# A change to a kernel

A Trainium2 kernel in raw Bass. Each change is traced through the code before it is run; then its result is given, and at the end why.

## The inputs

From the reference program:

~~~python
D_MODEL = 1024
BATCH = 1
SEQ = 512
DEPTH = 1
DEC_BATCH = 1
DEC_SEQ = 256
PAST_LEN = 128
D_MIX = D_MODEL
ATTN_WIDTH = D_MIX // 2
POOL_WIDTH = D_MIX - ATTN_WIDTH
V_HEAD_DIM = 128
MLA_HEADS = ATTN_WIDTH // V_HEAD_DIM
QK_NOPE_DIM = 128
QK_ROPE_DIM = 64
QK_DIM = QK_NOPE_DIM + QK_ROPE_DIM
Q_LORA_RANK = 384
KV_LORA_RANK = 256
ROPE_THETA = 10000.0
Q_BLOCK = 128
POOL_WINDOWS = (2, 4, 8, 16)
N_POOL_GROUPS = len(POOL_WINDOWS)
POOL_CH = POOL_WIDTH // N_POOL_GROUPS
IN_WIDTH = Q_LORA_RANK + KV_LORA_RANK + QK_ROPE_DIM + POOL_WIDTH
N_GROUPS = 4
EXPERTS_PER_GROUP = 8
N_EXPERTS = N_GROUPS * EXPERTS_PER_GROUP
TOP_K = 2
EXPERT_HIDDEN = 256
EPS = 1e-6
kernel_name = "hymba_mla_pool_hmoe_encoder"
_drawn_inputs = setup_inputs
def setup_inputs(seed: int = 0) -> dict:
    key = jax.random.key(seed)
    ks = jax.random.split(key, 22)
    f32 = jnp.float32
    def nrm(k, shape, fan_in):
        return jax.random.normal(k, shape, f32) * (fan_in ** -0.5)
    def gain(k, shape):
        return 1.0 + 0.1 * jax.random.normal(k, shape, f32)
    return {
        "x_prompt": jax.random.normal(ks[0], (BATCH, SEQ, D_MODEL), f32),
        "x_sample": jax.random.normal(ks[1], (DEC_BATCH, DEC_SEQ, D_MODEL), f32),
        "g_attn_norm": gain(ks[2], (DEPTH, D_MODEL)),
        "w_in": nrm(ks[3], (DEPTH, D_MODEL, IN_WIDTH), D_MODEL),
        "g_q_lat": gain(ks[4], (DEPTH, Q_LORA_RANK)),
        "g_kv_lat": gain(ks[5], (DEPTH, KV_LORA_RANK)),
        "w_uq": nrm(ks[6], (DEPTH, Q_LORA_RANK, MLA_HEADS * QK_DIM), Q_LORA_RANK),
        "w_ukv": nrm(ks[7], (DEPTH, KV_LORA_RANK, MLA_HEADS * (QK_NOPE_DIM + V_HEAD_DIM)), KV_LORA_RANK),
        "g_q_head": gain(ks[8], (DEPTH, QK_DIM)),
        "g_k_head": gain(ks[9], (DEPTH, QK_DIM)),
        "w_pool": nrm(ks[10], (DEPTH, N_POOL_GROUPS, POOL_CH, POOL_CH), POOL_CH),
        "pool_scale": gain(ks[11], (DEPTH, POOL_WIDTH)),
        "w_out": nrm(ks[12], (DEPTH, D_MIX, D_MODEL), D_MIX),
        "g_ffn_norm": gain(ks[13], (DEPTH, D_MODEL)),
        "w_group_router": nrm(ks[14], (DEPTH, D_MODEL, N_GROUPS), D_MODEL),
        "b_group_router": 0.01 * jax.random.normal(ks[15], (DEPTH, N_GROUPS), f32),
        "w_expert_router": nrm(ks[16], (DEPTH, D_MODEL, N_EXPERTS), D_MODEL),
        "b_expert_router": 0.01 * jax.random.normal(ks[17], (DEPTH, N_EXPERTS), f32),
        "w_gate": nrm(ks[18], (DEPTH, N_EXPERTS, D_MODEL, EXPERT_HIDDEN), D_MODEL),
        "w_up": nrm(ks[19], (DEPTH, N_EXPERTS, D_MODEL, EXPERT_HIDDEN), D_MODEL),
        "w_down": nrm(ks[20], (DEPTH, N_EXPERTS, EXPERT_HIDDEN, D_MODEL), EXPERT_HIDDEN),
    }
def setup_inputs(seed=0):
    import zlib
    import numpy as np
    out = dict(_drawn_inputs(seed))
    spreads = {}
    factors = {'g_q_lat': 3.152,
     'g_q_head': 3.731,
     'g_k_head': 3.481,
     'b_group_router': 46.914,
     'b_expert_router': 4.928}
    for name, (base, spread) in spreads.items():
        noise = np.random.default_rng([zlib.crc32(name.encode()), seed]).standard_normal(out[name].shape)
        drawn = base * np.exp(spread * noise) if base else spread * noise
        out[name] = __import__('jax').numpy.asarray(drawn.astype(out[name].dtype))
    for name, factor in factors.items():
        out[name] = (out[name] * factor).astype(out[name].dtype)
    return out
~~~

## The kernel

This version passes the check below. Parts that the changes do not touch are left out, as marked.

~~~python
from contextlib import ExitStack
import numpy as np
import concourse.bass as bass
from concourse import mybir
from concourse.alu_op_type import AluOpType as ALU
F32 = mybir.dt.float32
F32R = mybir.dt.float32r
BF16 = mybir.dt.bfloat16
I32 = mybir.dt.int32
U32 = mybir.dt.uint32
ACT = mybir.ActivationFunctionType
AX = mybir.AxisListType
P = 128
D = 1024
KD = D // P
SEQS = (512, 256)
T = sum(SEQS)
NT = T // P
FIRST = (0, SEQS[0] // P)
TILES = tuple(s // P for s in SEQS)
H = 4
DN, DR, DV = 128, 64, 128
DQK = DN + DR
RQ, RKV = 384, 256
KQ, KKV = RQ // P, RKV // P
NU = 512
NG, GC = 4, 128
# ... lines 28 to 31 left out
EG, EPG = 4, 8
E = EG * EPG
FH = 256
LANE = 64
PAIRS = E // 2
PASSES = T // LANE
# ... lines 38 to 40 left out
SCALE = float(DQK) ** -0.5
BIG = 1e30
C_ID, C_LTRI, C_IOTA = 0, P, 2 * P
# ... lines 44 to 46 left out
def host_constants():
# ... lines 48 to 56 left out
    rope = np.concatenate([cos, sin, cos, sin], -1).astype(np.float32)
# ... lines 58 to 68 left out
        for kind in range(3):
# ... lines 70 to 73 left out
    tokens = (np.arange(P)[:, None] + P * np.arange(NT)[None, :]).astype(np.int32)
    slots = np.broadcast_to((T + np.arange(2 * LANE))[None, :, None], (PASSES, 2 * LANE, PAIRS))
    slots = np.ascontiguousarray(slots.reshape(-1, 1).astype(np.int32))
    zeros = np.zeros((P, D), np.float32)
# ... lines 78 to 84 stand in the diff
        def sem(name):
            return ctx.enter_context(nc.semaphore(name))
        def region(size, *groups):
            got = []
            for group in groups:
                with ExitStack() as one:
                    used = 0
                    for name, shape, dt in group:
                        got.append(one.enter_context(nc.sbuf_tensor(name, shape, dt)))
                        used += (int(np.prod(shape[1:])) * (2 if dt == BF16 else 4) + 31) // 32 * 32
                    assert used <= size, (group[0][0], used, size)
            hold = group[0][0] + "_region"
# ... lines 97 to 110 stand in the diff
            W_BYTES,
            [("expert_w1", [P, 2, 3, 2 * D], F32)],
# ... lines 113 to 115 left out
        (qT, kT, w_in_hi, o_hi, pool_hi, w_out_hi, pool_lo0, w2, xT, s_act, hid, hT) = region(
            2 * H * T * 4 + KD * IN_W * 4,
            [("qT", [P, H, T], F32), ("kT", [P, H, T], F32), ("w_in_hi", [P, KD, IN_W], F32R)],
            [("o_hi", [P, H, T], F32R), ("pool_hi", [P, NG, T], F32R), ("w_out_hi", [P, KD, D], F32R),
# ... lines 120 to 134 stand in the diff
            [("w_uq_hi", [P, KQ, H * DQK], F32R), ("w_ukv_sb", [P, KKV, H * (DN + DV)], F32),
             ("x_sb", [P, 2, D], F32), ("aT_hi", [P, KD, P], F32R),
# ... lines 137 to 154 left out
        V_ATTN, V_Q, V_KV, V_NOPE, V_POOL = 0, KD, KD + KQ, KD + KQ + KKV, KD + KQ + KKV + 2
        ps = ctx.enter_context(nc.psum_tensor("ps", [P, 8, 512], F32))
        ident = consts[:, C_ID:C_ID + P]
# ... lines 158 to 162 left out
        gains_in, setup_dram = sem("gains_in"), sem("setup_dram")
# ... lines 164 to 167 left out
        x_res_in, g_ffn_in = sem("x_res_in"), sem("g_ffn_in")
# ... lines 169 to 185 left out
        s_ready, row_max, neg_max, exp_done, recip_done, p_done, p_tr = (
            sem(n) for n in ("s_ready", "row_max", "neg_max", "exp_done", "recip_done", "p_done", "p_tr"))
# ... lines 188 to 194 stand in the diff
        wts_done, val_done, slot_a_done, slot_b_done, slot_mm = (
# ... lines 196 to 202 stand in the diff
                self.o = o
                self.gathered = [sem(f"{prefix}gathered{b}") for b in range(3 if o == 0 else 1)]
                self.x_tr, self.x_act, self.x_dve = sem(prefix + "x_tr"), sem(prefix + "x_act"), sem(prefix + "x_dve")
                self.gu_mm, self.silu_done = sem(prefix + "gu_mm"), sem(prefix + "silu_done")
                self.gate_done, self.hid_done = sem(prefix + "gate_done"), sem(prefix + "hid_done")
                self.h_tr, self.hT_done, self.y_mm = sem(prefix + "h_tr"), sem(prefix + "hT_done"), sem(prefix + "y_mm")
                self.y_act, self.y_dve, self.added = sem(prefix + "y_act"), sem(prefix + "y_dve"), sem(prefix + "added")
        main, over = PassSignals("main_", 0), PassSignals("more_", 1)
# ... lines 211 to 222 left out
        def load_pair(sp, j, b, parts=range(6)):
            for n in parts:
                what, lane = n // 2, n % 2
                if n >= 3:
                    sp.wait_ge(part_in[n - 3], 16 * (j + 1))
                elif not (isinstance(j, int) and j == 0):
                    sp.wait_ge(part_in[n + 3], 16 * j)
                name, k = ("w_gate", "w_up", "w_down")[what], 2 if what == 2 else KD
                src = a[name][0, bass.ds(PAIRS * lane + j, 1)].rearrange("e (p k) f -> p (e k f)", k=k)
                sp.dma_start(weights[b][:, lane, what, :], src).then_inc(part_in[n], 16)
# ... lines 233 to 261 left out
        def pT_copy(eng, m, u):
# ... lines 263 to 267 left out
            dst = pT[:, u, 0:TILES[s], qt * P:(qt + 1) * P]
            src = ps[:, 4 + u, 0:SEQS[s]].rearrange("p (c t) -> p c t", c=TILES[s])
# ... lines 270 to 276 left out
        def o_copy(eng, m, u):
            eng.wait_ge(pv_done, 2 * last_of_head.index(m) + u + 1)
            place, n, h = o_place(m)
            if u == 0:
                eng.activation(o_hi[:, h, place], ps[:, 6, 0:n], ACT.Copy).then_inc(o_act, 1)
            else:
                eng.tensor_copy(o_hi[:, h + 1, place], ps[:, 7, 0:n]).then_inc(o_dve, 1)
        def o_split(dve, m):
            g = last_of_head.index(m)
            place, n, h = o_place(m)
            for u, high_done in ((1, o_dve), (0, o_act)):
# ... lines 288 to 294 stand in the diff
            def load_x(i):
# ... lines 296 to 299 left out
                sp.dma_start(w_in_raw[:, k, :], a["w_in"][0, k * P:(k + 1) * P, :]).then_inc(w_row_in[k], 16)
# ... lines 301 to 313 stand in the diff
                small += [(g_rope[:, 2 * n, :], g.partition_broadcast(P)),
                          (g_rope[:, 2 * n + 1, 0:half], g[:, half:DR].partition_broadcast(P)),
                          (g_rope[:, 2 * n + 1, half:DR], g[:, 0:half].partition_broadcast(P))]
            with nc.allow_non_contiguous_dma(reason="a few hundred short rows"):
# ... lines 318 to 326 stand in the diff
                load_x(i)
# ... lines 328 to 337 left out
            for k in range(KD):
                if k >= 3:
                    sp.wait_ge(w_out_lo_done, k - 2)
# ... lines 341 to 379 stand in the diff
            sp.reg_mov(more, 0)
            def refill(j, b):
                todo = sp.value_load(counts_i[0:1, 3, bass.ds(j - 3, 1)], min_val=0, max_val=PASSES - 1)
                sp.reg_add(more, more, todo)
                passes = sp.snap(more)
                def used(kind):
                    sp.wait_ge(kind(main), j - 2)
                    sp.wait_ge(kind(over), passes)
# ... lines 388 to 397 left out
        def _(pe):
            def x_transposes(i):
# ... lines 400 to 403 left out
                for k in range(KD):
                    mm = pe.transpose(ps[:, k // 4, (k % 4) * P:(k % 4 + 1) * P], x_sb[:, i % 2, k * P:(k + 1) * P], ident)
                    if k % 4 == 3:
                        mm.then_inc(x_tr, 1)
            def split_product(dst, ks, l_hi, l_lo, r_hi, r_lo, first=True, last=True, lo_ready=None):
# ... lines 409 to 413 left out
                for k in ks:
                    mm = pe.matmul(dst, l_lo(k), r_hi(k), start=False, stop=(last and k == ks[-1]))
# ... lines 416 to 605 left out
            def out_part(i, n, pool_part):
# ... lines 607 to 616 left out
                mm = split_product(dst, range(H, KD), lambda k: pool_hi[:, k - H, t],
# ... lines 618 to 620 left out
            def h_transposes(i, half):
# ... lines 622 to 624 left out
                for k in range(4):
                    c = half * 512 + k * P
                    mm = pe.transpose(ps[:, 4, k * P:(k + 1) * P], h_sb[:, i % 2, c:c + P], ident)
                mm.then_inc(a2_tr, 1)
            def logits(i, half):
# ... lines 630 to 635 left out
                for k in range(4 * half, 4 * half + 4):
                    mm = pe.matmul(ps[:, 7, 0:EG + E], a2T[:, k, :], w_router[:, k, :], start=(k == 0), stop=(k == KD - 1))
                if half == 1:
                    mm.then_inc(lg_mm, 1)
            def ranks(i):
                pe.wait_ge(mask_done, i + 1)
                if i >= 1:
                    pe.wait_ge(pos_done, i)
                pe.matmul(ps[:, 6, 0:E], ones_bf, m_sum[:, 0, :], start=True, stop=False)
# ... lines 645 to 653 stand in the diff
                out_part(i, 0, False)
# ... lines 655 to 672 left out
            slots(NT - 1)
            pe.wait_ge(pos_done, NT)
            pe.matmul(ps[:, 6, 128:128 + E], ones_bf, m_sum[:, 0, :], start=True, stop=True).then_inc(total_mm, 1)
            pe.wait_ge(counts_done, 1)
# ... lines 677 to 684 stand in the diff
                pe.wait_ge(q.x_dve, n + 1)
                for g in range(2):
                    if q is main:
                        for lane in range(2):
                            pe.wait_ge(part_in[2 * g + lane], 16 * (n + 1))
                    for k in range(KD):
                        for lane in range(2):
                            r = slice(lane * LANE, (lane + 1) * LANE)
                            mm = pe.matmul(ps[r, 2, g * FH:(g + 1) * FH], xT[:, q.o, k, r], w_gu(b, lane, k, g),
                                           start=(k == 0), stop=(k == KD - 1))
                mm.then_inc(q.gu_mm, 1)
            def hidden_transposes(q, n):
                pe.wait_ge(q.hid_done, n + 1)
                for k in range(2):
                    mm = pe.transpose(ps[:, 3, k * P:(k + 1) * P], hid[:, q.o, k, :], ident)
                mm.then_inc(q.h_tr, 1)
            def down(q, b, n):
                pe.wait_ge(q.hT_done, n + 1)
                for half in range(2):
                    for k in range(2):
                        for lane in range(2):
                            r = slice(lane * LANE, (lane + 1) * LANE)
                            mm = pe.matmul(ps[r, 4 + half, :], hT[:, q.o, k, r], w_dn(b, lane, k, half),
# ... lines 708 to 733 left out
        def _(act):
# ... lines 735 to 767 left out
            for i in range(NT):
                S = stats[:, i, :]
# ... lines 770 to 814 left out
            for m, (s, hp, qt) in enumerate(units):
                n = SEQS[s]
                for u in range(2):
# ... lines 818 to 821 left out
                    act.activation(p_sb[:, w % 4, 0:n], ps[:, 2 * (m % 2) + u, 0:n], ACT.Exp, bias=a_stat[:, w % 4, 1:2],
                                   scale=SCALE, accum_out=a_stat[:, w % 4, 2:3]).then_inc(exp_done, 1)
# ... lines 824 to 848 left out
            def square_h(i, half):
                act.wait_ge(h_done, 2 * i + half + 1)
                if i >= 1:
                    act.wait_ge(h_rstd, i)
                act.activation(h_junk[:, half * 512:(half + 1) * 512], h_sb[:, i % 2, half * 512:(half + 1) * 512], ACT.Square,
                               scale=1.0 / 32.0, accum_out=route_f[:, 400 + half:401 + half]).then_inc(h_sq, 1)
            def hT_out(i, half):
                act.wait_ge(a2_tr, 2 * i + half + 1)
                if i >= 1:
# ... lines 858 to 877 stand in the diff
                    route_exps(i - 1)
                hT_out(i, 0)
# ... lines 880 to 918 stand in the diff
            run_pairs(act, pair)
        @block.vector
        def _(dve):
            steps = {"rope": 0, "route": 0}
            def link(kind, signal, ins):
                steps[kind] += 1
                ins.then_inc(signal, 1)
                dve.wait_ge(signal, steps[kind])
# ... lines 927 to 957 left out
                link("rope", rope_step, dve.tensor_tensor(t[:, 1, :, half:DR], x[:, :, 0:half], hi, ALU.mult))
# ... lines 959 to 969 left out
            for i in range(NT):
                S = stats[:, i, :]
                pt = i - FIRST[0 if i < FIRST[1] else 1]
                cT_copy(i)
                if i == 0:
# ... lines 975 to 979 left out
                    dve.wait_ge(gains_in, 16 * N_GAINS)
                    for n in range(4):
# ... lines 982 to 987 stand in the diff
                    aT_low(i + 1)
                if i >= 1:
                    dve.wait_ge(r_tr, i)
                    dve.tensor_copy(rT[:, :, (i - 1) * P:i * P], ps[:, 7, :].rearrange("p (n t) -> p n t", n=4)).then_inc(rT_done, 1)
                dve.wait_ge(q_sq, i + 1)
                dve.tensor_reduce(S[:, 12:16], junk[:, 0:H * DQK].rearrange("t (h w) -> t h w", h=H), AX.X, ALU.add).then_inc(q_ss, 1)
# ... lines 994 to 1060 left out
                                             scalar=gains[:, V_POOL + g:V_POOL + g + 1], in1=pool_hi[:, g, place].bitcast(F32),
                                             op0=ALU.mult, op1=ALU.subtract).then_inc(mix_done, 1)
# ... lines 1063 to 1087 stand in the diff
                dve.wait_ge(lg_mm, i + 1)
                dve.wait_ge(h_rstd, i + 1)
# ... lines 1090 to 1107 left out
                step(dve.max(RF[:, 144:152], RF[:, 192:192 + E]))
                dve.tensor_tensor(RF[:, 178:179], RF[:, 145:146], RF[:, 144:145], ALU.subtract).then_inc(exp_in, 1)
                step(dve.max_index(route_u[:, 8:16], RF[:, 144:152], RF[:, 192:192 + E]))
                step(dve.tensor_copy(RF[:, 182:184], route_u[:, 8:10]))
# ... lines 1112 to 1118 stand in the diff
                dve.tensor_scalar(RF[:, 188:189], RF[:, 182:183], float(PAIRS), float(LANE), ALU.is_ge, ALU.mult)
                step(dve.tensor_scalar(RF[:, 189:190], RF[:, 182:183], float(PAIRS), float(LANE * PAIRS - PAIRS), ALU.is_ge, ALU.mult))
            def route_weights(i):
# ... lines 1122 to 1134 stand in the diff
                dve.wait_ge(mask_done, i + 1)
                rank = ps[:, 6, 0:E]
                for c in range(2):
                    ins = dve.tensor_tensor_reduce(out=RF[:, 320 + E * c:320 + E * (c + 1)], in0=RF[:, 224 + E * c:224 + E * (c + 1)],
# ... lines 1139 to 1150 left out
            def table_place(i):
# ... lines 1152 to 1160 left out
                dve.tensor_tensor(m_sum[:, 0, :], m_sum[:, 0, :], m_sum[:, 1, :], ALU.add).then_inc(pos_done, 1)
            for i in range(NT):
# ... lines 1163 to 1166 left out
                residual(i, 1)
                if i >= 1:
# ... lines 1169 to 1176 stand in the diff
            table_place(NT - 1)
            dve.wait_ge(slot_mm, NT)
            for lane in range(2):
                r = slice(lane * LANE, (lane + 1) * LANE)
                dve.tensor_scalar(idx_all[r, 0:PAIRS], ps[r, 5, PAIRS * lane:PAIRS * (lane + 1)], spare_row[r], None,
                                  ALU.add).then_inc(idx_done, 1)
# ... lines 1183 to 1189 stand in the diff
            c = RF[0:1, 224:224 + E]
            link("route", route_step, dve.tensor_copy(c, ps[0:1, 6, 128:128 + E]))
# ... lines 1192 to 1195 left out
            dve.tensor_scalar(counts_i[0:1, 3, :], counts_i[0:1, 0, :], 6, None, ALU.arith_shift_right).then_inc(counts_done, 1)
            dve.wait_ge(counts_done, 1)
            dve.wait_ge(idx_done, 5)
# ... lines 1199 to 1216 stand in the diff
                dve.wait_ge(q.h_tr, n + 1)
                dve.tensor_copy(hT[:, q.o, :, :], ps[:, 3, 0:FH].rearrange("p (k t) -> p k t", k=2)).then_inc(q.hT_done, 1)
            def y_copy(q, n, buf):
                dve.wait_ge(q.y_mm, n + 1)
                y_free(dve, q, n)
                dve.tensor_copy(y_sb[:, buf, 512:1024], ps[:, 5, :]).then_inc(q.y_dve, 1)
# ... lines 1223 to 1243 left out
        def _(pool):
            steps = [0]
            def step(ins):
# ... lines 1247 to 1252 stand in the diff
            def x_part(i):
                S = stats[:, i, :]
# ... lines 1255 to 1259 left out
            for i in range(NT):
                S = stats[:, i, :]
# ... lines 1262 to 1280 left out
            for k in range(KD):
                pool.wait_ge(w_out_hi_done, k + 1)
# ... lines 1283 to 1288 stand in the diff
                    pool.indirect_dma_start(
                        out=slot_table, out_offset=bass.IndirectOffsetOnAxis(ap=idx_pos[:, i, c:c + 1], axis=0),
                        in_=tok_ids[:, i:i + 1], in_offset=None).then_inc(slots_stored, 16)
            def h_part(i):
                pool.wait_ge(h_sq, 2 * (i + 1))
                step(pool.tensor_scalar(route_f[:, 402:403], route_f[:, 400:401], EPS, route_f[:, 401:402], ALU.add, ALU.add))
                pool.tensor_tensor(route_f[:, 404 + i:405 + i], route_f[:, 402:403], neg_half[:, 0:1], ALU.pow).then_inc(h_rstd, 1)
            for i in range(NT):
# ... lines 1297 to 1312 stand in the diff
            def more_gathers():
                gather(more_rows[:, :], table, idx_now[:, 6:7], over.gathered[0])
                gather(more_gate[:, :], gate_table, idx_now[:, 6:7], over.gathered[0])
# ... lines 1316 to 1319 left out
            def set_idx(col, j):
                pool.tensor_copy(idx_now[:, col:col + 1], idx_all[:, bass.ds(j, 1)]).then_inc(idx_set, 1)
            def gather_pair(j, b, count):
                set_idx(b, j)
                ready((idx_set, count))
# ... lines 1325 to 1331 stand in the diff
                    pool.dma_start(idx_now[:, 6:7], src[bass.ds(p, 1), :, bass.ds(j, 1)].rearrange("a s c -> (a s) c")).then_inc(over_idx_in, 16)
# ... lines 1333 to 1336 left out
            def first_more_gather(j):
                todo = pool.value_load(counts_i[0:1, 3, bass.ds(j, 1)], min_val=0, max_val=PASSES - 1)
                with pool.If(todo > 0):
                    pool.tensor_copy(idx_now[:, 6:7], idx_more[:, bass.ds(j, 1)]).then_inc(more_set, 1)
# ... lines 1341 to 1351 left out
            def pair(j, i, b, last):
# ... lines 1353 to 1372 left out
                if not last:
                    first_more_gather(j + 1)
            def add_count(j):
# ... lines 1376 to 1381 stand in the diff
            pool.wait_ge(counts_done, 1)
            pool.wait_ge(gates_stored, 16 * NT)
# ... lines 1384 to 1386 left out
            pool.wait_ge(main.added, 16 * PAIRS)
            pool.wait_ge(main.gathered[PAIRS % 3], 16 * (PAIRS // 3 + 1))
# ... lines 1389 to 1407 left out
~~~

## The check

Each version is built for the chip and then run in the instruction-level simulator with its race detector on. The run must end, and the outputs must be finite and agree with the reference within bounds. A version can fail by a data race, a semaphore race, a deadlock, NaN or inf, wrong values, a read of memory that it has not written, or a refusal by the build. The simulator fills memory that was never written with NaN and refuses most reads of bytes that still belong to an earlier tile.

## Change 1, to the kernel above

~~~diff
--- before.py
+++ after.py
@@ -78,7 +78,7 @@
     return {"consts": c, "rope": rope, "band": band.reshape(P, -1), "tokens": tokens, "slots": slots, "zeros": zeros}
 def build(nc, a, out):
     table = nc.dram_tensor("token_rows", [T, D], F32, kind="Internal").ap()
-    gate_table = nc.dram_tensor("token_gates", [T, E], F32, kind="Internal").ap()
+    gate_table = nc.dram_tensor("token_gates", [T, E + 1], F32, kind="Internal").ap()
     slot_table = nc.dram_tensor("slot_tokens", [PASSES * BLOCK, 1], I32, kind="Internal").ap()
     ctx = ExitStack()
     with ctx:
@@ -97,14 +97,15 @@
             ctx.enter_context(nc.sbuf_tensor(hold, [P, size // 4], F32))
             return got
         (consts, bf_consts, gains, tok_ids, neg_half, idx_pos, counts_i, m_sum, w_router, g_router,
-         idx_all, idx_more, idx_now, gate_all, gate, gate_rows) = region(
-            4448,
+         idx_all, idx_more, idx_now, gate_all, gate, gate_rows, g_x) = region(
+            4608,
             [("consts_sb", [P, C_W], F32), ("bf_consts", [P, 2, P], BF16), ("gains", [P, N_VEC], F32),
              ("tok_ids", [P, NT], I32), ("neg_half", [P, 8], F32),
              ("idx_pos", [P, NT, 2], I32), ("counts_i", [1, 4, PAIRS], I32), ("m_sum", [P, 2, E], BF16),
              ("w_router", [P, KD, EG + E], F32), ("g_router", [P, KD], F32),
              ("idx_all", [P, PAIRS + 1], I32), ("idx_more", [P, PAIRS], I32), ("idx_now", [P, 7], I32),
-             ("gate_all", [P, PAIRS], F32), ("gate", [P, 4], F32), ("gate_rows", [P, 2, E], F32)])
+             ("gate_all", [P, PAIRS, 2], F32), ("gate", [P, 4, 2], F32), ("gate_rows", [P, 2, E + 1], F32),
+             ("g_x", [P, KD], F32)])
         ATT_FLOATS = 12 * 512 + 2 * T + NG * 3 * BANDW + NG * GC + 16
         W_BYTES = 2 * (2 * KD * FH + 2 * D) * 4
         (w1, w_in_raw, w_uq_raw, w_in_lo, w_uq_lo, q_x, w_out_lo, o_lo, w_out_raw0) = region(
@@ -120,15 +121,15 @@
              ("pool_lo0", [P, 2, T], F32R)],
             [("expert_w2", [P, 2, 3, 2 * D], F32), ("xT", [P, 2, KD, P], F32), ("s_act", [P, 2, FH], F32),
              ("hid", [P, 2, 2, P], F32), ("hT", [P, 2, 2, P], F32)])
-        (rT, v_sb, u_sb, x_res, h_sb, rows, a2T, g_ffn, route_f, route_u, route_i, h_junk, r_bias, slot_a, slot_b,
+        (rT, v_sb, u_sb, x_res, h_sb, a2T, route_f, route_u, route_i, h_junk, r_bias, slot_a, slot_b,
          g_rows, more_rows, more_gate, y_sb) = region(
             3 * H * T * 4,
             [("rT", [P, 4, T], F32), ("v_sb", [P, NT, H * DV], F32), ("u_sb", [P, NT, NU], F32)],
-            [("x_res", [P, D], F32), ("h_sb", [P, 2, D], F32), ("rows", [P, 2, D], F32),
-             ("a2T", [P, KD, P], F32), ("g_ffn", [P, D], F32), ("route_f", [P, 420], F32),
+            [("x_res", [P, D], F32), ("h_sb", [P, 2, D], F32),
+             ("a2T", [P, KD, P], F32), ("route_f", [P, 420], F32),
              ("route_u", [P, 24], U32), ("route_i", [P, 2, 2], I32), ("h_junk", [P, D], F32), ("r_bias", [P, EG + E], F32),
-             ("slot_a", [P, 2, P], F32), ("slot_b", [P, 2, 2 * E], F32)],
-            [("g_rows", [P, 3, D], F32), ("more_rows", [P, D], F32), ("more_gate", [P, E], F32), ("y_sb", [P, 4, D], F32)])
+             ("slot_a", [P, 2, P], F32), ("slot_b", [P, 2, 3, E], F32)],
+            [("g_rows", [P, 3, D], F32), ("more_rows", [P, D], F32), ("more_gate", [P, E + 1], F32), ("y_sb", [P, 4, D], F32)])
         (w_uq_hi, w_ukv, x_sb, aT_hi, aT_lo, cn, cT_hi, cT_lo, cT_kv, junk, q_n, q_r, k_n, k_raw, k_r, rope_t, rope_k,
          rope_tab, stats, p_sb, pT, dT, band, w_pool, a_stat, w_out_raw1, w_out_raw2, _, pool_lo2, w0) = region(
             57472,
@@ -188,7 +189,7 @@
         pT_act, pT_dve = sem("pT_act"), sem("pT_dve")
         pv_done, o_act, o_dve, o_lo_done = sem("pv_done"), sem("o_act"), sem("o_dve"), sem("o_lo_done")
         d_mm, dT_done, mix_mm, mix_done = sem("d_mm"), sem("dT_done"), sem("mix_mm"), sem("mix_done")
-        o_mm, h_done, h_sq, h_rstd, a2_done = (sem(n) for n in ("o_mm", "h_done", "h_sq", "h_rstd", "a2_done"))
+        o_mm, h_done, h_sq, h_rstd = (sem(n) for n in ("o_mm", "h_done", "h_sq", "h_rstd"))
         a2_tr, a2T_done, lg_mm, lg_bias = (sem(n) for n in ("a2_tr", "a2T_done", "lg_mm", "lg_bias"))
         route_step, route_exp, exp_in = (sem(n) for n in ("route_step", "route_exp", "exp_in"))
         mask_done, rank_mm, pos_done, gates_done = (sem(n) for n in ("mask_done", "rank_mm", "pos_done", "gates_done"))
@@ -196,7 +197,7 @@
             sem(n) for n in ("wts_done", "val_done", "slot_a_done", "slot_b_done", "slot_mm"))
         h_stored, rows_stored, gates_stored, slots_stored = (
             sem(n) for n in ("h_stored", "rows_stored", "gates_stored", "slots_stored"))
-        total_mm, counts_done, last_scaled = sem("total_mm"), sem("counts_done"), sem("last_scaled")
+        total_mm, counts_done, router_in = sem("total_mm"), sem("counts_done"), sem("router_in")
         idx_done, idx_rest_in, idx_set = sem("idx_done"), sem("idx_rest_in"), sem("idx_set")
         class PassSignals:
             def __init__(self, prefix, o):
@@ -288,7 +289,8 @@
                 dve.wait_ge(high_done, g + 1)
                 dve.tensor_tensor(o_lo[:, h + u, place], ps[:, 6 + u, 0:n], o_hi[:, h + u, place].bitcast(F32),
                                   ALU.subtract).then_inc(o_lo_done, 1)
-        N_GAINS = 11
+        N_GAINS = 7
+        N_ROUTER = 5
         block = ctx.enter_context(nc.Block())
         @block.sync
         def _(sp):
@@ -301,13 +303,7 @@
             load_x(1)
             sp.dma_start(w_uq_raw[:, :, :], a["w_uq"][0].rearrange("(k p) n -> p k n", k=KQ)).then_inc(w_uq_in, 16)
             sp.dma_start(w_ukv[:, :, :], a["w_ukv"][0].rearrange("(k p) n -> p k n", k=KKV)).then_inc(w_ukv_in, 16)
-            small = [
-                (rope_tab[:, :, :, :].rearrange("p n t r -> p (n t r)"), a["rope"]),
-                (tok_ids[:, :], a["tokens"]),
-                (w_router[:, :, 0:EG], a["w_group_router"][0].rearrange("(k p) n -> p k n", k=KD)),
-                (w_router[:, :, EG:], a["w_expert_router"][0].rearrange("(k p) n -> p k n", k=KD)),
-                (g_router[:, :], a["g_ffn_norm"][0].rearrange("(k p) -> p k", k=KD)),
-            ]
+            small = [(rope_tab[:, :, :, :].rearrange("p n t r -> p (n t r)"), a["rope"])]
             half = DR // 2
             for n, name in enumerate(("g_q_head", "g_k_head")):
                 g = a[name][0:1, DN:DQK]
@@ -318,9 +314,6 @@
                 for dst, src in small:
                     sp.dma_start(dst, src).then_inc(gains_in, 16)
             assert len(small) == N_GAINS
-            sp.dma_start(slot_table.rearrange("(a b) c -> a (b c)", a=P),
-                         a["slots"].rearrange("(a b) c -> a (b c)", a=P)).then_inc(setup_dram, 16)
-            sp.dma_start(out[T:T + P, :], a["zeros"]).then_inc(setup_dram, 16)
             for i in range(2, NT):
                 sp.wait_ge(x_sq, i - 1)
                 sp.wait_ge(x_tr, 2 * (i - 1))
@@ -341,39 +334,18 @@
                 sp.dma_start(w_out_raw[k % 3][:, :], a["w_out"][0, k * P:(k + 1) * P, :]).then_inc(w_row_in[k], 16)
             sp.wait_ge(d_mm, NG)
             sp.dma_start(x_res[:, :], x_dram(0)).then_inc(x_res_in, 16)
-            sp.dma_start(g_ffn[:, :], a["g_ffn_norm"].partition_broadcast(P)).then_inc(g_ffn_in, 16)
             sp.dma_start(r_bias[:, 0:EG], a["b_group_router"].partition_broadcast(P)).then_inc(g_ffn_in, 16)
             sp.dma_start(r_bias[:, EG:], a["b_expert_router"].partition_broadcast(P)).then_inc(g_ffn_in, 16)
             sp.wait_ge(mix_mm, NG)
             sp.wait_ge(dT_done, 2 * NG)
             sp.wait_ge(w_out_lo_done, KD)
             load_pair(sp, 0, 0)
-            def store_rows(i):
-                sp.wait_ge(a2_done, i + 1)
-                if i >= 1:
-                    sp.wait_ge(rows_stored, 16 * i)
-                sp.dma_start(table[i * P:(i + 1) * P, :], rows[:, i % 2, :]).then_inc(rows_stored, 16)
-            def store_gates(i):
-                sp.wait_ge(gates_done, i + 1)
-                if i >= 1:
-                    sp.wait_ge(gates_stored, 16 * i)
-                sp.dma_start(gate_table[i * P:(i + 1) * P, :], gate_rows[:, i % 2, :]).then_inc(gates_stored, 16)
             for i in range(NT):
                 sp.wait_ge(h_done, 2 * (i + 1))
                 sp.dma_start(out[i * P:(i + 1) * P, :], h_sb[:, i % 2, :]).then_inc(h_stored, 16)
                 if i + 1 < NT:
                     sp.dma_start(x_res[:, :], x_dram(i + 1)).then_inc(x_res_in, 16)
-                else:
-                    load_pair(sp, 1, 1, range(2))
-                if i >= 1:
-                    store_rows(i - 1)
-                if i >= 2:
-                    store_gates(i - 2)
-            store_rows(NT - 1)
-            store_gates(NT - 2)
-            load_pair(sp, 1, 1, range(2, 4))
-            store_gates(NT - 1)
-            load_pair(sp, 1, 1, range(4, 6))
+            load_pair(sp, 1, 1)
             load_pair(sp, 2, 2)
             sp.wait_ge(counts_done, 1)
             more = sp.alloc_register("more_total")
@@ -645,9 +617,9 @@
                 pe.matmul(ps[:, 6, 0:E], ltri_bf, m_sum[:, 1, :], start=False, stop=True).then_inc(rank_mm, 1)
             def slots(i):
                 pe.wait_ge(slot_a_done, i + 1)
-                pe.wait_ge(slot_b_done, 2 * (i + 1))
+                pe.wait_ge(slot_b_done, 3 * (i + 1))
                 for c in range(2):
-                    mm = pe.matmul(ps[:, 5, 0:2 * E], slot_a[:, c, :], slot_b[:, c, :], start=(i == 0 and c == 0),
+                    mm = pe.matmul(ps[:, 5, 0:3 * E], slot_a[:, c, :], slot_b[:, c, :, :].rearrange("t n e -> t (n e)"), start=(i == 0 and c == 0),
                                    stop=(i == NT - 1 and c == 1))
                 mm.then_inc(slot_mm, 1)
             for i in range(NT):
@@ -677,8 +649,9 @@
             def gather_transposes(q, src, landed, uses):
                 pe.wait_ge(landed, 16 * uses)
                 banks = 0 if q is main else 6
+                blocks = src.rearrange("t (p k) -> t k p", k=KD)
                 for k in range(KD):
-                    mm = pe.transpose(ps[:, banks + k // 4, (k % 4) * P:(k % 4 + 1) * P], src[:, k * P:(k + 1) * P], ident)
+                    mm = pe.transpose(ps[:, banks + k // 4, (k % 4) * P:(k % 4 + 1) * P], blocks[:, k, :], ident)
                 mm.then_inc(q.x_tr, 1)
             def gate_up(q, b, n):
                 pe.wait_ge(q.x_act, n + 1)
@@ -858,20 +831,30 @@
                     act.wait_ge(lg_mm, i)
                 act.activation(a2T[:, 4 * half:4 * half + 4, :], ps[:, 4, :].rearrange("p (k t) -> p k t", k=4),
                                ACT.Copy).then_inc(a2T_done, 1)
+            def store_row(i):
+                if i >= 1:
+                    act.wait_ge(rows_stored, 16 * i)
+                act.dma_start(table[i * P:(i + 1) * P, :], h_sb[:, i % 2, :]).then_inc(rows_stored, 16)
+            def store_gates(i):
+                act.wait_ge(gates_done, i + 1)
+                if i >= 1:
+                    act.wait_ge(gates_stored, 16 * i)
+                act.dma_start(gate_table[i * P:(i + 1) * P, :], gate_rows[:, i % 2, :]).then_inc(gates_stored, 16)
+            def slot_part(i, n, col):
+                for c in range(2):
+                    ins = act.activation(slot_b[:, c, n, :], route_f[:, 224 + E * c:224 + E * (c + 1)], ACT.Copy,
+                                         scale=route_f[:, col(c):col(c) + 1])
+                ins.then_inc(slot_b_done, 1)
             def slot_gates(i):
+                act.wait_ge(mask_done, i + 1)
+                if i >= 1:
+                    act.wait_ge(slot_mm, i)
+                slot_part(i, 2, lambda c: 404 + i)
                 act.wait_ge(wts_done, i + 1)
-                if i >= 1:
-                    act.wait_ge(slot_mm, i)
-                for c in range(2):
-                    ins = act.activation(slot_b[:, c, E:2 * E], route_f[:, 224 + E * c:224 + E * (c + 1)], ACT.Copy,
-                                         scale=route_f[:, 185 + c:186 + c])
-                ins.then_inc(slot_b_done, 1)
+                slot_part(i, 1, lambda c: 410 + c)
             def slot_values(i):
                 act.wait_ge(val_done, i + 1)
-                for c in range(2):
-                    ins = act.activation(slot_b[:, c, 0:E], route_f[:, 224 + E * c:224 + E * (c + 1)], ACT.Copy,
-                                         scale=route_f[:, 396 + c:397 + c])
-                ins.then_inc(slot_b_done, 1)
+                slot_part(i, 0, lambda c: 396 + c)
             for i in range(NT):
                 square_h(i, 0)
                 if i >= 1:
@@ -880,39 +863,40 @@
                 if i >= 1:
                     slot_gates(i - 1)
                 square_h(i, 1)
+                store_row(i)
                 hT_out(i, 1)
                 if i >= 1:
                     slot_values(i - 1)
+                    store_gates(i - 1)
             last = NT - 1
-            act.wait_ge(h_rstd, NT)
-            act.wait_ge(h_sq, 2 * NT)
-            act.activation(h_junk[:, :].rearrange("t (k p) -> t p k", k=KD),
-                           h_sb[:, last % 2, :].rearrange("t (p k) -> t p k", k=KD), ACT.Copy,
-                           scale=route_f[:, 404 + last:405 + last]).then_inc(last_scaled, 1)
             route_exps(last)
             slot_gates(last)
             slot_values(last)
+            store_gates(last)
             act.wait_ge(counts_done, 1)
             def x_copy(q, n):
                 act.wait_ge(q.x_tr, n + 1)
                 bank = 0 if q is main else 6
-                act.activation(xT[:, q.o, 0:4, :], ps[:, bank, :].rearrange("p (k t) -> p k t", k=4), ACT.Copy).then_inc(q.x_act, 1)
-            def silu(q, n):
+                for k in range(4):
+                    ins = act.activation(xT[:, q.o, k, :], ps[:, bank, k * P:(k + 1) * P], ACT.Copy, scale=g_x[:, k:k + 1])
+                ins.then_inc(q.x_act, 1)
+            def silu(q, n, g):
                 act.wait_ge(q.gu_mm, n + 1)
-                act.activation(s_act[:, q.o, :], ps[:, 2, 0:FH], ACT.Silu).then_inc(q.silu_done, 1)
+                act.wait_ge(q.gate_done, (n + 1) if q is main else 3 * (n + 1))
+                act.activation(s_act[:, q.o, :], ps[:, 2, 0:FH], ACT.Silu, scale=gate[:, g, 1:2]).then_inc(q.silu_done, 1)
             def y_copy(q, n, buf):
                 act.wait_ge(q.y_mm, n + 1)
                 y_free(act, q, n)
                 act.activation(y_sb[:, buf, 0:512], ps[:, 4, :], ACT.Copy).then_inc(q.y_act, 1)
             more_passes = passes_counter(act)
             def pair(j, i, b, last):
-                silu(main, j)
+                silu(main, j, b)
                 if not last:
                     x_copy(main, j + 1)
                 y_copy(main, j, b)
                 def again(n, p):
                     x_copy(over, n)
-                    silu(over, n)
+                    silu(over, n, 3)
                     y_copy(over, n, 3)
                 more_passes(j, again)
             x_copy(main, 0)
@@ -982,6 +966,8 @@
                         dve.tensor_tensor(rope_tab[:, n, :, :], rope_tab[:, n, :, :],
                                           g_rope[:, n, :].unsqueeze(1).to_broadcast([P, 4, DR]), ALU.mult).then_inc(tables_set, 1)
                     dve.wait_ge(tables_set, 4)
+                if i == 1:
+                    dve.wait_ge(router_in, 16 * N_ROUTER)
                     dve.tensor_tensor(w_router[:, :, :], w_router[:, :, :],
                                       g_router[:, :].unsqueeze(2).to_broadcast([P, KD, EG + E]), ALU.mult).then_inc(tables_set, 1)
                 if 1 <= i < NT - 1:
@@ -1063,25 +1049,18 @@
             RF = route_f
             dve.wait_ge(d_mm, NG)
             dve.memset(RF[:, 128:136], -3e38).then_inc(bf_set, 1)
-            dve.wait_ge(g_ffn_in, 48)
+            dve.wait_ge(g_ffn_in, 32)
             def residual(i, n):
                 if n == 0:
                     dve.wait_ge(x_res_in, 16 * (i + 1))
                     if i >= 2:
                         dve.wait_ge(h_stored, 16 * (i - 1))
-                        dve.wait_ge(a2_done, i - 1)
+                        dve.wait_ge(rows_stored, 16 * (i - 1))
                         dve.wait_ge(h_sq, 2 * (i - 1))
                         dve.wait_ge(a2_tr, 2 * (i - 1))
                 dve.wait_ge(o_mm, 2 * i + n + 1)
                 dve.tensor_tensor(h_sb[:, i % 2, n * 512:(n + 1) * 512], ps[:, 2 * (i % 2) + n, :], x_res[:, n * 512:(n + 1) * 512],
                                   ALU.add).then_inc(h_done, 1)
-            def second_norm(i):
-                dve.wait_ge(h_rstd, i + 1)
-                if i >= 2:
-                    dve.wait_ge(rows_stored, 16 * (i - 1))
-                dve.scalar_tensor_tensor(out=rows[:, i % 2, 0:D].rearrange("t (k p) -> t p k", k=KD),
-                                         in0=h_sb[:, i % 2, :].rearrange("t (p k) -> t p k", k=KD), scalar=route_f[:, 404 + i:405 + i],
-                                         in1=g_ffn[:, :].rearrange("t (p k) -> t p k", k=KD), op0=ALU.mult, op1=ALU.mult).then_inc(a2_done, 1)
             def step(ins):
                 link("route", route_step, ins)
             def route(i):
@@ -1112,7 +1091,7 @@
                 if i >= 1:
                     dve.wait_ge(rank_mm, i)
                     dve.wait_ge(pos_done, i)
-                    dve.wait_ge(slot_b_done, 2 * i)
+                    dve.wait_ge(slot_b_done, 3 * i)
                 dve.tensor_scalar(RF[:, 224:224 + E], iota, RF[:, 182:183], None, ALU.is_equal)
                 step(dve.tensor_scalar(RF[:, 256:256 + E], iota, RF[:, 183:184], None, ALU.is_equal))
                 dve.tensor_tensor(m_sum[:, 1, :], RF[:, 224:224 + E], RF[:, 256:256 + E], ALU.add).then_inc(mask_done, 1)
@@ -1122,13 +1101,15 @@
                 dve.wait_ge(route_exp, 2 * (i + 1))
                 step(dve.tensor_scalar(RF[:, 184:185], RF[:, 179:180], 1.0, RF[:, 177:178], ALU.add, ALU.mult))
                 step(dve.reciprocal(RF[:, 185:186], RF[:, 184:185]))
-                dve.tensor_tensor(RF[:, 186:187], RF[:, 185:186], RF[:, 179:180], ALU.mult).then_inc(wts_done, 1)
+                step(dve.tensor_tensor(RF[:, 410:411], RF[:, 185:186], RF[:, 404 + i:405 + i], ALU.mult))
+                dve.tensor_tensor(RF[:, 411:412], RF[:, 410:411], RF[:, 179:180], ALU.mult).then_inc(wts_done, 1)
             def gate_row(i):
                 dve.wait_ge(wts_done, i + 1)
                 if i >= 2:
                     dve.wait_ge(gates_stored, 16 * (i - 1))
-                step(dve.tensor_scalar(RF[:, 288:288 + E], RF[:, 256:256 + E], RF[:, 186:187], None, ALU.mult))
-                dve.scalar_tensor_tensor(out=gate_rows[:, i % 2, :], in0=RF[:, 224:224 + E], scalar=RF[:, 185:186],
+                dve.tensor_copy(gate_rows[:, i % 2, E:], RF[:, 404 + i:405 + i])
+                step(dve.tensor_scalar(RF[:, 288:288 + E], RF[:, 256:256 + E], RF[:, 411:412], None, ALU.mult))
+                dve.scalar_tensor_tensor(out=gate_rows[:, i % 2, 0:E], in0=RF[:, 224:224 + E], scalar=RF[:, 410:411],
                                          in1=RF[:, 288:288 + E], op0=ALU.mult, op1=ALU.add).then_inc(gates_done, 1)
             def slot_of(i):
                 dve.wait_ge(rank_mm, i + 1)
@@ -1169,8 +1150,6 @@
                     slot_of(i - 1)
                     table_place(i - 1)
                     gate_row(i - 1)
-                if i + 1 < NT:
-                    second_norm(i)
             route(NT - 1)
             route_weights(NT - 1)
             slot_of(NT - 1)
@@ -1183,7 +1162,8 @@
             dve.tensor_copy(idx_all[:, PAIRS:], spare_row).then_inc(idx_done, 1)
             for lane in range(2):
                 r = slice(lane * LANE, (lane + 1) * LANE)
-                dve.tensor_copy(gate_all[r, :], ps[r, 5, E + PAIRS * lane:E + PAIRS * (lane + 1)]).then_inc(idx_done, 1)
+                dve.tensor_copy(gate_all[r, :, :].rearrange("t j n -> t n j"),
+                                ps[r, 5, E:3 * E].rearrange("t (n e) -> t n e", n=2)[:, :, PAIRS * lane:PAIRS * (lane + 1)]).then_inc(idx_done, 1)
             gate_row(NT - 1)
             dve.wait_ge(total_mm, 1)
             dve.wait_ge(gates_done, NT)
@@ -1199,18 +1179,20 @@
             def x_copy(q, n):
                 dve.wait_ge(q.x_tr, n + 1)
                 bank = 1 if q is main else 7
-                dve.tensor_copy(xT[:, q.o, 4:8, :], ps[:, bank, :].rearrange("p (k t) -> p k t", k=4)).then_inc(q.x_dve, 1)
+                dve.tensor_tensor(xT[:, q.o, 4:8, :], ps[:, bank, :].rearrange("p (k t) -> p k t", k=4),
+                                  g_x[:, 4:8].unsqueeze(2).to_broadcast([P, 4, P]), ALU.mult).then_inc(q.x_dve, 1)
             def gates(j, g):
-                dve.tensor_copy(gate[:, g:g + 1], gate_all[:, bass.ds(j, 1)]).then_inc(main.gate_done, 1)
+                dve.tensor_copy(gate[:, g:g + 1, :], gate_all[:, bass.ds(j, 1), :]).then_inc(main.gate_done, 1)
             def more_gates(j):
                 for lane in range(2):
                     r = slice(lane * LANE, (lane + 1) * LANE)
-                    dve.tensor_copy(gate[r, 3:4], more_gate[r, bass.ds(j + PAIRS * lane, 1)]).then_inc(over.gate_done, 1)
+                    dve.tensor_copy(gate[r, 3, 0:1], more_gate[r, bass.ds(j + PAIRS * lane, 1)]).then_inc(over.gate_done, 1)
+                dve.tensor_copy(gate[:, 3, 1:2], more_gate[:, E:]).then_inc(over.gate_done, 1)
             def hidden(q, n, g):
                 dve.wait_ge(q.silu_done, n + 1)
-                dve.wait_ge(q.gate_done, (n + 1) if q is main else 2 * (n + 1))
+                dve.wait_ge(q.gate_done, (n + 1) if q is main else 3 * (n + 1))
                 dve.scalar_tensor_tensor(out=hid[:, q.o, :, :].rearrange("t k p -> t p k"),
-                                         in0=s_act[:, q.o, :].rearrange("t (p k) -> t p k", k=2), scalar=gate[:, g:g + 1],
+                                         in0=s_act[:, q.o, :].rearrange("t (p k) -> t p k", k=2), scalar=gate[:, g, 0:1],
                                          in1=ps[:, 2, FH:2 * FH].rearrange("t (p k) -> t p k", k=2),
                                          op0=ALU.mult, op1=ALU.mult).then_inc(q.hid_done, 1)
             def hT_copy(q, n):
@@ -1247,6 +1229,16 @@
                 steps[0] += 1
                 ins.then_inc(stat_step, 1)
                 pool.wait_ge(stat_step, steps[0])
+            with nc.allow_non_contiguous_dma(reason="short rows"):
+                for dst, src in ((tok_ids[:, :], a["tokens"]),
+                                 (w_router[:, :, 0:EG], a["w_group_router"][0].rearrange("(k p) n -> p k n", k=KD)),
+                                 (w_router[:, :, EG:], a["w_expert_router"][0].rearrange("(k p) n -> p k n", k=KD)),
+                                 (g_router[:, :], a["g_ffn_norm"][0].rearrange("(k p) -> p k", k=KD)),
+                                 (g_x[:, :], a["g_ffn_norm"][0].rearrange("(p k) -> p k", k=KD))):
+                    pool.dma_start(dst, src).then_inc(router_in, 16)
+            pool.dma_start(slot_table.rearrange("(a b) c -> a (b c)", a=P),
+                           a["slots"].rearrange("(a b) c -> a (b c)", a=P)).then_inc(setup_dram, 16)
+            pool.dma_start(out[T:T + P, :], a["zeros"]).then_inc(setup_dram, 16)
             step(pool.memset(neg_half[:, :], -0.5))
             def power(dst, src, n):
                 return pool.tensor_tensor(dst, src, neg_half[:, 0:n], ALU.pow)
@@ -1283,6 +1275,7 @@
                 pool.tensor_tensor(w_out_lo[:, k, :], w_out_raw[k % 3][:, :], w_out_hi[:, k, :].bitcast(F32),
                                    ALU.subtract).then_inc(w_out_lo_done, 1)
             pool.wait_ge(setup_dram, 32)
+            pool.wait_ge(router_in, 16 * N_ROUTER)
             def fill_slots(i):
                 pool.wait_ge(pos_done, i + 1)
                 for c in range(2):
@@ -1297,16 +1290,9 @@
                 h_part(i)
                 if i >= 2:
                     fill_slots(i - 2)
-            last = NT - 1
-            pool.wait_ge(last_scaled, 1)
-            pool.wait_ge(rows_stored, 16 * (last - 1))
-            pool.tensor_tensor(rows[:, last % 2, :].rearrange("t (k p) -> t k p", k=KD),
-                               h_junk[:, :].rearrange("t (k p) -> t k p", k=KD),
-                               g_ffn[:, :].rearrange("t (p k) -> t k p", k=KD), ALU.mult).then_inc(a2_done, 1)
             fill_slots(NT - 2)
             pool.wait_ge(idx_done, 3)
             pool.wait_ge(rows_stored, 16 * NT)
-            pool.wait_ge(h_stored, 16 * NT)
             def gather(dst, src, idx, done):
                 pool.indirect_dma_start(out=dst, out_offset=None, in_=src, in_offset=bass.IndirectOffsetOnAxis(ap=idx, axis=0),
                                         bounds_check=T - 1, oob_is_err=False).then_inc(done, 16)
@@ -1325,7 +1311,8 @@
                 gather(g_rows[:, b, :], table, idx_now[:, b:b + 1], main.gathered[b])
             def add_rows(q, n, buf, idx):
                 pool.indirect_dma_start(out=out, out_offset=bass.IndirectOffsetOnAxis(ap=idx, axis=0),
-                                        in_=y_sb[:, buf, :], in_offset=None, compute_op=ALU.add).then_inc(q.added, 16)
+                                        in_=y_sb[:, buf, :], in_offset=None, compute_op=ALU.add,
+                                        bounds_check=T - 1, oob_is_err=False).then_inc(q.added, 16)
             def more_gather(j, p):
                 src = slot_table.rearrange("(a s j) c -> a s (j c)", s=2 * LANE, j=PAIRS)
                 with nc.allow_non_contiguous_dma(reason="128 indices"):
@@ -1376,6 +1363,7 @@
                 return 2 * PAIRS - 1 if isinstance(j, int) and j == PAIRS - 1 else 2 * j + 2
             gather(g_rows[:, 0, :], table, idx_all[:, 0:1], main.gathered[0])
             gather(g_rows[:, 1, :], table, idx_all[:, 1:2], main.gathered[1])
+            pool.wait_ge(h_stored, 16 * NT)
             fill_slots(NT - 1)
             pool.wait_ge(slots_stored, 2 * NT * 16)
             pool.dma_start(idx_more[:, :], slot_table[BLOCK:2 * BLOCK, :].rearrange("(s j) c -> s (j c)", j=PAIRS)).then_inc(idx_rest_in, 16)
~~~

### Trace

1. Hunks in order.
 - `gate_table` becomes E+1 wide.
 - The constants region grows 4448 to 4608 bytes: `gate_all` and `gate` get a second column, `gate_rows` is 33 wide, `g_x` is new.
 - `rows` and `g_ffn` go, `slot_b` is [P,2,3,E], `more_gate` is 33 wide, so that region's offsets shift.
 - `a2_done` and `last_scaled` go, `router_in` comes. `N_GAINS` is 7.
 - Router, token, slot and zero loads move from SP to Pool.
 - Row and gate stores move from SP to Act. Row stores now read `h_sb`.
 - `load_pair(sp, 1, 1)` is whole and earlier.
 - `slots` covers 96 columns of bank 5. Gather transposes read stepped columns.
 - `x_copy` multiplies by `g_x`, `silu` scales by `gate[:, g, 1:2]`.
 - `second_norm` goes. Weights are folded with rstd in columns 410 and 411.
 - `add_rows` gets a bounds check. The `h_stored` wait moves behind two gathers.

2. Space. `gate_all` 64 to 128 bytes, `gate` 32 after rounding both times, `gate_rows` 256 to 288, `g_x` 32: growth 128, so at most 4576 of 4608. All five regions: 4608 + 49152 + 63488 + 36864 + 57472 = 211584. The Trainium skill's SBUF page gives about 208 KiB usable; about 1,200 bytes remain. The gather group is 12288 + 4096 + 160 + 16384 = 32928 of 36864. It fits.

3. Is the algebra kept? Gate and up products now use h·g without rstd. `silu` applies rstd through `scale`, and `hid` multiplies by `gate[:, g, 0:1]`, which is weight·rstd, to scale the up half. Column 410 is `RF[185]*RF[404+i]`, and 411 is that times `RF[179]`; before, 186 was 185·179. It agrees.

4. Layout. Before, rows were stored as (k p). Now they are natural, and `blocks[:, k, :]` picks columns p·8+k. `g_x` is loaded as "(p k) -> p k", so element [p,k] is g[8p+k]; the weights use the same "(p k)". It matches. Act scales k 0 to 3 one by one, and Vector multiplies 4 to 7 from one PSUM and one SBUF input, which is legal.

5. Counts. `small` holds 1 + 6 = 7 entries. Pool issues five loads, so `router_in` reaches 80 = 16·5, which Vector awaits at i = 1 and Pool before `tok_ids`. Act reads `g_x` only after `counts_done`, raised by Vector after its `router_in` wait. `tables_set` still gets its fifth increment; its reader in the router product is left out. `g_ffn_in` now tops out at 32 with a printed wait for 32; waits on it in left-out lines are not visible.

6. Slots. Per tile Act raises `slot_b_done` three times: n = 2, 1, 0. PE waits 3(i+1). Vector's mask rewrite in `route(i)` waits 3·i, at i = 5 that is 15, reached by `slot_values(4)` in Act's iteration 5, and `slot_of(4)` precedes `route(5)`, so nothing cycles. Column 404+i comes from Pool: `route` waits `h_rstd` i+1 before `mask_done`, which Act awaits. `gate_all` takes bank 5 columns 32:96 as [64,2,16], which equals its rearranged output.

7. Act's stores. `store_row(i)` follows `square_h(i, 1)`, which waits `h_done` 2i+2, and waits `rows_stored` 16·i, so one is in flight. `residual(i)` waits 16(i−1) before rewriting the slot. `store_gates(i-1)` waits for Vector's `gate_row(i-1)`, which needs only earlier Act work. For the last tile, `gate_row(5)` comes after `slot_mm` 6, which needs `slot_values(5)`, issued before the blocking wait. No cycle.

8. The tensor_copy into `gate_rows[:, i % 2, E:]` carries no increment. Two later Vector instructions follow, the first with a wait on its own completion, before `gates_done`; Vector is strict FIFO per the Trainium skill's TensorE page on queue depths. The store is covered.

9. `gate` now has Act as a second reader. `hidden` waits `silu_done` before Vector goes on, so the next write of that slot follows Act's read. For the extra pass, three increments per pass match 3(n+1) in both `silu` and `hidden`. `hidden` already waited on `gate_done` on Vector itself, so the gate copies are issued before it.

10. Aliasing after the shift. `more_rows` lies on `a2T` (12288), `more_gate` on the start of `route_f`, `y_sb` on `route_f` through `slot_b` (16544 to 24256). All are written after `counts_done`, when Vector's, Act's and PE's routing reads are over. Skipped out-of-range gather rows leave old finite bytes: `v_sb` once covered 12288 to 24576. Their results are dropped by the new bound in `add_rows`; main padding also has gate 0.

11. `load_pair(sp, 1, 1)` overwrites the raw and low weights and `o_lo`. SP has waited `h_done` 12, so every output product is finished. The chained `part_in` waits are inside the function.

12. The moved wait: `g_rows[:, 1, :]` is bytes 4096 to 8192, exactly `h_sb[:, 0, :]`. Is tile 4's store to `out` finished before that gather? Nothing printed waits for its `h_stored` (80): `residual(5)` waits only 64. `rows_stored` 96 covers the table stores alone. The one link is the SP queue: the `x_res` load for tile 5 is issued after the store, and `residual(5)` waits `x_res_in` 96. The skill's DMA page says completion is not FIFO per issuing engine.

13. Does the check count that link? Look at `h_stored` in `residual(i)`: stores i−2 and i−1 may both be in flight on one semaphore, and the wait for 16(i−1) could be met by either unless queue order, through `x_res_in` waited just before, settles it. The kernel before the change carries this pattern and passes a detector of semaphore races, which suggests that the detector does order one queue's DMAs. Then store 4 precedes `x_res_in` 96, `residual(5)`, and the gather. That is inference, so the place stays open. `g_rows[:, 0]` lies on `x_res`, whose last read is `residual(5)`; `g_rows[:, 2]` on `h_sb[:, 1]` is gathered after the moved wait, and so are the adds to `out`.

14. Weighing. Arithmetic, counts, shapes, space and slot reuse close. The riskiest access is the gather into `g_rows[:, 1, :]`, held only by `dve.wait_ge(x_res_in, 16 * (i + 1))` behind tile 4's store on the same queue. If that order is not counted, a race is the first failure. A pass is forecast, with that doubt.

Verdict before the run: it passes the check (chance of passing: 60 in 100).

### Result

The version passed the check. It also gave the right result on a Trainium2 chip.

## Why change 1 passed

A near version deadlocked:

~~~text
DeadlockException: Deadlock detected!
simulate(): machine quiescent with 51 timeline(s) still parked — deadlock:
  core 0 I-124: parked on SemWait { wait: SyncWait { sync_type: semaphore, id: 192, ant_name: Some("h_done"), wait_mode: sem_ge_imm, wait_value: Some(2), wait_reg: None }, receive_overhead_ns: 0 }
  core 0 I-1547: parked on SemWait { wait: SyncWait { sync_type: semaphore, id: 192, ant_name: Some("h_done"), wait_mode: sem_ge_imm, wait_value: Some(1), wait_reg: None }, receive_overhead_ns: 29 }
~~~

From that version to this one:

~~~diff
--- before.py
+++ after.py
@@ -1050,5 +1050,5 @@
             dve.wait_ge(d_mm, NG)
             dve.memset(RF[:, 128:136], -3e38).then_inc(bf_set, 1)
-            dve.wait_ge(g_ffn_in, 48)
+            dve.wait_ge(g_ffn_in, 32)
             def residual(i, n):
                 if n == 0:
~~~

The change removes one of the three DMAs that raise `g_ffn_in`: `sp.dma_start(g_ffn[:, :], ...)` goes together with the buffer. The two `r_bias` loads remain, so by the code the semaphore ends at 2 × 16 = 32. The version keeps step with `dve.wait_ge(g_ffn_in, 32)`. A wait whose value exceeds the sum of all its increments never ends; the printed increments decide that here.

The near version differs only in that line and still waits for 48. Vector would stop there, ahead of `residual(0, 0)`, whose add carries the first `.then_inc(h_done, 1)`, so `h_done` stays at 0. The message fits. I-124, parked on `h_done` 2, is likely SP's `sp.wait_ge(h_done, 2 * (i + 1))` at i = 0. I-1547, parked on `h_done` 1, is likely PE's `pe.wait_ge(h_done, 2 * i + half + 1)` in `h_transposes` at i = 0, half = 0, which stands in left-out lines. The message shows two of 51 parked timelines and does not print the wait on `g_ffn_in`, so the link to it is read from the code.

The other removed signals went with their printed waits: `a2_done` became `rows_stored` in `residual`, and `last_scaled` lost both its increment and its wait.

The trace in hindsight. The forecast was right. Step 5 decided it: "`g_ffn_in` now tops out at 32 with a printed wait for 32", which is the line where the near version broke. Step 14 ranked another access as riskiest.

Step 5 left waits in omitted lines open; the pass shows that none blocked this run. Step 13 guessed how the detector treats one queue's DMAs. The pass shows only that no race was reported for the gather into `g_rows[:, 1, :]`, not why. The right result on the chip does not prove the order of tile 4's store either.

To carry over. When a change deletes a DMA or an instruction that raises a shared semaphore, add up the increments that remain and compare the sum with every printed wait on that semaphore.
